# A change to a kernel

A Trainium2 kernel in raw Bass. Each change is traced through the code before it is run; then its result is given, and at the end why.

## The inputs

From the reference program:

~~~python
D_MODEL = 1024
BATCH = 1
SEQ = 512
DEPTH = 2
DEC_BATCH = 8
DEC_SEQ = 1
PAST_LEN = 4096
PAGE_SIZE = 128
N_EVEN = (DEPTH + 1) // 2
N_ODD = DEPTH // 2
D_POOL = D_MODEL // 2
POOL_WINDOWS = (2, 4, 8, 16)
N_POOL_GROUPS = len(POOL_WINDOWS)
POOL_GROUP_DIM = D_POOL // N_POOL_GROUPS
POOL_HIST = max(POOL_WINDOWS) - 1
D_CONV = D_MODEL // 2
CONV_WIDTH = 3
CONV_HIST = CONV_WIDTH - 1
D_IN_EVEN = D_POOL + 3 * D_CONV
D_SGU = D_MODEL
CHUNK = 128
N_SGU_HEADS = 8
SGU_HEAD_DIM = D_SGU // N_SGU_HEADS
N_GROUPS = 4
EXPERTS_PER_GROUP = 4
N_EXPERTS = N_GROUPS * EXPERTS_PER_GROUP
TOP_K = 2
D_EXPERT = 512
EPS = 1e-6
kernel_name = "hybrid_pool_conv_sgu_hmoe_step"
_drawn_inputs = setup_inputs
def setup_inputs(seed: int = 0) -> dict:
    key = jax.random.key(seed)
    ks = jax.random.split(key, 24)
    f32 = jnp.float32
    def nrm(k, shape, scale):
        return jax.random.normal(k, shape, f32) * scale
    return {
        "x_prompt": nrm(ks[0], (BATCH, SEQ, D_MODEL), 1.0),
        "x_sample": nrm(ks[1], (DEC_BATCH, DEC_SEQ, D_MODEL), 1.0),
        "state_pool": nrm(ks[2], (N_EVEN, DEC_BATCH, POOL_HIST, D_POOL), 1.0),
        "state_conv": nrm(ks[3], (N_EVEN, DEC_BATCH, CONV_HIST, D_CONV), 1.0),
        "norm_mix": 1.0 + nrm(ks[4], (DEPTH, D_MODEL), 0.05),
        "w_in_even": nrm(ks[5], (N_EVEN, D_MODEL, D_IN_EVEN), D_MODEL ** -0.5),
        "w_pool": nrm(ks[6], (N_EVEN, N_POOL_GROUPS, POOL_GROUP_DIM, POOL_GROUP_DIM), POOL_GROUP_DIM ** -0.5),
        "pool_scale": 1.0 + nrm(ks[7], (N_EVEN, D_POOL), 0.1),
        "conv_w": nrm(ks[8], (N_EVEN, CONV_WIDTH, D_CONV), CONV_WIDTH ** -0.5),
        "w_out_even": nrm(ks[9], (N_EVEN, D_POOL + D_CONV, D_MODEL), (D_POOL + D_CONV) ** -0.5),
        "w_in_odd": nrm(ks[10], (N_ODD, D_MODEL, 2 * D_SGU), D_MODEL ** -0.5),
        "sgu_norm": 1.0 + nrm(ks[11], (N_ODD, D_SGU), 0.05),
        "w_sgu": nrm(ks[12], (N_ODD, N_SGU_HEADS, CHUNK, CHUNK), CHUNK ** -0.5),
        "b_sgu": 1.0 + nrm(ks[13], (N_ODD, N_SGU_HEADS, CHUNK), 0.1),
        "w_out_odd": nrm(ks[14], (N_ODD, D_SGU, D_MODEL), D_SGU ** -0.5),
        "norm_ffn": 1.0 + nrm(ks[15], (DEPTH, D_MODEL), 0.05),
        "w_router_group": nrm(ks[16], (DEPTH, D_MODEL, N_GROUPS), D_MODEL ** -0.5),
        "b_router_group": nrm(ks[17], (DEPTH, N_GROUPS), 0.01),
        "w_router_expert": nrm(ks[18], (DEPTH, D_MODEL, N_EXPERTS), D_MODEL ** -0.5),
        "b_router_expert": nrm(ks[19], (DEPTH, N_EXPERTS), 0.01),
        "w_gate": nrm(ks[20], (DEPTH, N_EXPERTS, D_MODEL, D_EXPERT), D_MODEL ** -0.5),
        "w_up": nrm(ks[21], (DEPTH, N_EXPERTS, D_MODEL, D_EXPERT), D_MODEL ** -0.5),
        "w_down": nrm(ks[22], (DEPTH, N_EXPERTS, D_EXPERT, D_MODEL), D_EXPERT ** -0.5),
        "norm_final": 1.0 + nrm(ks[23], (D_MODEL,), 0.05),
    }
def setup_inputs(seed=0):
    import zlib
    import numpy as np
    out = dict(_drawn_inputs(seed))
    spreads = {}
    factors = {'b_router_group': 6.733, 'b_router_expert': 4.366}
    for name, (base, spread) in spreads.items():
        noise = np.random.default_rng([zlib.crc32(name.encode()), seed]).standard_normal(out[name].shape)
        drawn = base * np.exp(spread * noise) if base else spread * noise
        out[name] = __import__('jax').numpy.asarray(drawn.astype(out[name].dtype))
    for name, factor in factors.items():
        out[name] = (out[name] * factor).astype(out[name].dtype)
    return out
~~~

## The kernel

This version passes the check below. Parts that the changes do not touch are left out, as marked.

~~~python
from contextlib import ExitStack
import concourse.bass as bass
from concourse import mybir
F32 = mybir.dt.float32
F32R = mybir.dt.float32r
BF16 = mybir.dt.bfloat16
I32 = mybir.dt.int32
U32 = mybir.dt.uint32
ALU = mybir.AluOpType
ACT = mybir.ActivationFunctionType
AX_X = mybir.AxisListType.X
P = 128
D = 1024
SEQ = 512
NS = 8
T = SEQ + NS
PARTS = [(0, 2 * P), (2 * P, T)]
NT = 5
ROWS = [P, P, P, P, NS]
KC = D // P
NG, EPG = 4, 4
NE = NG * EPG
DE = 512
FC = DE // P
PH, CH = 15, 2
WINDOWS = (2, 4, 8, 16)
NH = 8
EPS = 1e-6
MAX_OVER = 8
MAX_BLOCKS = NE + MAX_OVER
TABLE = MAX_BLOCKS + 2
BIG = -3.0e38
def need(eng, sem, count):
    if isinstance(count, int) and count <= 0:
        return
    eng.wait_ge(sem, count)
class Chain:
    def __init__(self, eng, sem):
        self.eng, self.sem, self.n = eng, sem, 0
    def __call__(self, ins):
        self.n += 1
        ins.then_inc(self.sem, 1)
        self.eng.wait_ge(self.sem, self.n)
def trunk(nc, x_prompt, x_sample, state_pool, state_conv, norm_mix, w_in_even, w_pool, pool_scale,
# ... lines 45 to 47 left out
    with ExitStack() as ctx:
        def sb(name, shape, dt=F32):
            return ctx.enter_context(nc.sbuf_tensor(name, shape, dt))
        def sb_split(name, shape):
            offset = (nc.sbuf_base + 31) // 32 * 32
            full = sb(name, shape)
            return full, nc.alloc_sbuf_tensor_at(name + "_r", shape, F32R, offset=offset)
        def sem(name):
            return ctx.enter_context(nc.semaphore(name))
        def dram(name, shape):
            return nc.dram_tensor(name, shape, F32, kind="Internal").ap()
# ... lines 59 to 77 left out
        NV = 9
        vecT = sb("vecT", [P, KC, NV])
        wr = sb("wr", [P, 2, KC, NG + NE])
        br = sb("br", [P, 2, NG + NE])
# ... lines 82 to 89 left out
        rs = sb("rs", [P, 5, NT])
        lg = sb("lg", [P, NT, NG + NE])
# ... lines 92 to 135 left out
        rT = arena_a[:, 0:KC * T].rearrange("p (c t) -> p c t", c=KC)
# ... lines 137 to 152 left out
        xs = arena_c[:, :].rearrange("p (j d) -> p j d", j=NT)
# ... lines 154 to 161 left out
        ps = ctx.enter_context(nc.psum_tensor("ps", [P, 8, 512], F32))
        def bank2(b):
            return ps[:, b:b + 2, :].rearrange("p b n -> p (b n)")
        ld_x = [sem(f"ld_x{j}") for j in range(NT)]
# ... lines 166 to 174 left out
        sq_done, rt_done, rc_done, xs_done = sem("sq_done"), sem("rt_done"), sem("rc_done"), sem("xs_done")
        tr_done, ev_d, ev_a = sem("tr_done"), sem("ev_d"), sem("ev_a")
# ... lines 177 to 182 left out
        wo_done, x_upd = sem("wo_done"), sem("x_upd")
# ... lines 184 to 186 left out
        lg_mm, lg_done = sem("lg_mm"), sem("lg_done")
# ... lines 188 to 197 left out
            moe[l]["ld_x"] = [sem(f"m{l}_ld_x{p}") for p in range(2)]
# ... lines 199 to 202 left out
        QUARTERS = [[2, 3, 0, 1], [2, 3, 0, 1]]
# ... lines 204 to 209 left out
        OUT_ORDER = [[0, 4, 1, 5, 2, 6, 3, 7], list(range(KC))]
        POOL_AFTER, POOL_BANK = [26, 28, 29, 31], [6, 4, 6, 4]
        PRODUCTS = ([(0, m, t) for t in range(2) for m in range(4)]
                    + [(q, m, t) for q in range(1, 4) for m in range(4) for t in range(2)])
        def tok(j):
            return slice(j * P, j * P + ROWS[j])
        def in_cols(w, q):
            return w[0].rearrange("(c p) n -> p c n", p=P)[:, :, q * 512:(q + 1) * 512]
        def as_kn(buf, k):
            return buf[:, 0:4096].rearrange("p (c n) -> p c n", c=k)
        def chunk_of(buf, m):
            return as_kn(buf, KC)[:, :, m * P:(m + 1) * P]
        def piece_of(buf, p):
            return as_kn(buf, KC)[:, 2 * p:2 * p + 2, :]
        def after_products(c):
            return 2 * c - 4
        def expert_view(w, l):
            return w[l].rearrange("e (c p) n -> e p c n", p=P)
        experts = [[expert_view(w, l) for w in (w_gate, w_up, w_down)] for l in range(2)]
        def load_pairs(eng):
            return NE // 2 + eng.value_load(table[0:1, 2 * TABLE:2 * TABLE + 1], min_val=0,
                                            max_val=MAX_OVER // 2)
        def run_blocks(eng, l, body):
            eng.wait_ge(table_ok, l + 1)
            pairs = load_pairs(eng)
            for b in range(3):
                body(b, b % 2, b, False)
            with eng.Fori(2, pairs) as i:
                body(2 * i - 1, 1, i, False)
                body(2 * i, 0, i, False)
            body(2 * pairs - 1, 1, pairs, True)
            return pairs
        def before_same(b, par, i):
            return b // 2 if isinstance(b, int) else (i - 1 if par == 1 else i)
        block = ctx.enter_context(nc.Block())
        def small_loads(sp):
            sp.dma_start(raw_hist, state_pool[0].rearrange("b t c -> (b t) c")).then_inc(ld_hist, 16)
            sp.dma_start(raw_chist, state_conv[0].rearrange("b t c -> (b t) c")).then_inc(ld_hist, 16)
            sp.dma_start(raw_ws, w_sgu[0].rearrange("h t s -> t h s")).then_inc(ld_ws, 16)
            sp.dma_start(wpool_sb[:, :, :], w_pool[0].rearrange("g c d -> c g d")).then_inc(ld_small, 16)
            for l in range(2):
                sp.dma_start(wr[:, l, :, 0:NG], w_rg[l].rearrange("(c p) e -> p c e", p=P)).then_inc(ld_small, 16)
                sp.dma_start(wr[:, l, :, NG:], w_re[l].rearrange("(c p) e -> p c e", p=P)).then_inc(ld_small, 16)
            sp.dma_start(br[:, :, 0:NG], b_rg.partition_broadcast(P)).then_inc(ld_small, 16)
            sp.dma_start(br[:, :, NG:], b_re.partition_broadcast(P)).then_inc(ld_small, 16)
            sp.dma_start(w00[:, :], w_sgu[0, :, 0, 0:1].rearrange("h a -> (h a)").partition_broadcast(NS),
                          allow_slow_non_contiguous=True).then_inc(ld_small, 16)
        @block.sync
        def _(sp):
            xp = x_prompt[0].rearrange("(j p) d -> j p d", p=P)
            for j in range(NT):
                src = xp[j] if j < 4 else x_sample.rearrange("b s d -> (b s) d")
                sp.dma_start(x[0:ROWS[j], j, :], src).then_inc(ld_x[j], 16)
            def projections(l, w_in, w_out):
                def quarter(n):
                    sp.dma_start(as_kn(quarter_buf[n], KC), in_cols(w_in, QUARTERS[l][n])
                                 ).then_inc(ld_in[l][n], 16)
# ... lines 267 to 273 left out
                    for j in range(NT):
                        sp.wait_ge(ld_y[0][j], 32)
                for h in range(2):
                    if l == 1:
                        sp.wait_ge(moe[0]["y_mm"], 2 * pairs - 1 + h)
                    sp.dma_start(as_kn(half_buf[h], KC),
                                 w_out[0].rearrange("(c p) n -> p c n", p=P)[:, :, h * 512:(h + 1) * 512]
                                 ).then_inc(ld_out[l][h], 16)
                for n in range(2, 4):
                    sp.wait_ge(mm_done, 32 * l + 8 * (n - 1))
                    quarter(n)
            def load_weights(l, k, par, src):
                sp.dma_start(as_kn(wbuf[k][par], KC if k < 2 else FC), src).then_inc(ld_w[l][k][par], 16)
            def experts_of(l):
                m = moe[l]
                sp.wait_ge(mm_done, 32 * (l + 1))
                load_weights(l, 1, 0, experts[l][1][0])
                load_weights(l, 0, 1, experts[l][0][1])
                for j in range(NT):
                    sp.wait_ge(xs_done, NT * (2 * l + 1) + j + 1)
                    sp.dma_start(xrows[j * P:j * P + ROWS[j], :], xs[0:ROWS[j], j, :]).then_inc(xs_st, 16)
                sp.wait_ge(wo_done, NT * (l + 1))
                load_weights(l, 0, 0, experts[l][0][0])
                sp.wait_ge(m["ld_x"][1], 16)
                load_weights(l, 2, 0, experts[l][2][0])
                load_weights(l, 1, 1, experts[l][1][1])
                load_weights(l, 2, 1, experts[l][2][1])
                sp.wait_ge(table_ok, l + 1)
                pairs = load_pairs(sp)
                with sp.Fori(1, pairs) as i:
                    for par in range(2):
                        b = 2 * i + par
                        e = sp.value_load(table[0:1, bass.ds(b, 1)], min_val=0, max_val=NE - 1)
                        for k, used in enumerate(("h1_mm", "h3_mm", "y_mm")):
                            sp.wait_ge(m[used], b - 1)
                            load_weights(l, k, par, experts[l][k][bass.ds(e, 1)].rearrange(
                                "a p c n -> (a p) c n"))
                return pairs
            projections(0, w_in_even, w_out_even)
            pairs = experts_of(0)
            projections(1, w_in_odd, w_out_odd)
            experts_of(1)
            yp = y_prompt[0].rearrange("(j p) d -> j p d", p=P)
            for j in range(NT):
                sp.wait_ge(fin_done, j + 1)
                dst = yp[j] if j < 4 else y_sample.rearrange("b s d -> (b s) d")
                sp.dma_start(dst, x[0:ROWS[j], j, :]).then_inc(fin_st, 16)
            sp.wait_ge(fin_st, 16 * NT)
# ... lines 322 to 324 left out
        def _(pool):
# ... lines 326 to 338 left out
            pool.memset(ss[:, :, :], 1.0)
            pool.memset(lg[:, :, :], 0.0)
            pool.iota(pri[:, :], [[-1, 4]], base=4, channel_multiplier=0, **flt)
            pool.iota(eidx[:, :], [[1, NE]], base=0, channel_multiplier=0, **flt)
# ... lines 343 to 352 left out
            pool.sem_inc(consts, 1)
            pool.wait_ge(tr_done, NT)
            step(pool.memset(zeros, 0.0))
            for k in range(NE, MAX_BLOCKS):
# ... lines 357 to 360 left out
            for l in range(2):
# ... lines 362 to 368 left out
                def gather_rows(b, par):
                    pool.wait_ge(m["ids"], b + 1)
                    if not isinstance(b, int):
                        pool.sem_inc(m["turn"], 1)
                    pool.indirect_dma_start(
                        out=xg[par], out_offset=None, in_=xrows[:, :],
                        in_offset=bass.IndirectOffsetOnAxis(ap=ids[:, par:par + 1], axis=0)
                    ).then_inc(m["ld_x"][par], 16)
                pool.wait_ge(xs_st, 16 * NT * (l + 1))
                gather_rows(0, 0)
# ... lines 379 to 381 left out
                def body(b, par, i, last):
                    if not last:
                        pool.wait_ge(m["xT_mm"], b + 1)
                        gather_rows(b + 2, par)
                    if isinstance(b, int) and b == 0:
                        return
                    pool.wait_ge(m["y_d"], b)
                    pool.wait_ge(m["y_a"], b)
                    pool.dma_start(yrows[bass.ds((b - 1) * P, P), :], yo[1 - par]
                                   ).then_inc(m["st_y"][1 - par], 16)
# ... lines 392 to 397 left out
                pool.wait_ge(m["st_y"][1], 16 * pairs)
                pool.wait_ge(m["ld_x"][0], 16 * pairs + 16)
                pool.sem_inc(results_in, 1)
                pool.wait_ge(results_in, l + 1)
                pool.wait_ge(slots_ok, l + 1)
                for j in range(NT):
                    for k in range(2):
                        q = 2 * j + k
                        if q >= 8:
                            pool.wait_ge(y_add, 2 * NT * l + q - 7)
                        pool.indirect_dma_start(
                            out=yg[q % 8][0:ROWS[j], :], out_offset=None, in_=yrows[:, :],
                            in_offset=bass.IndirectOffsetOnAxis(ap=slots[0:ROWS[j], k, j:j + 1],
                                                                axis=0)).then_inc(ld_y[l][j], 16)
        @block.tensor
        def _(pe):
            def transpose_tile(ph, j, src, first_bank):
                for c in range(KC):
                    last = pe.transpose(ps[:, first_bank + c // 4, (c % 4) * P:(c % 4) * P + ROWS[j]],
                                        src[0:ROWS[j], c * P:(c + 1) * P], ident[0:ROWS[j], 0:ROWS[j]])
                return last
            def normed_tile(ph, j):
                n = NT * ph + j
                pe.wait_ge(xs_done, n + 1)
                need(pe, ev_d, n - 1)
                need(pe, ev_a, n - 1)
                if ph % 2:
                    need(pe, lg_done, NT * (ph // 2) + j - 1 if j >= 2 else 0)
                transpose_tile(ph, j, xs[:, j, :], 4 + 2 * (j % 2)).then_inc(tr_done, 1)
            def split_product(out, stationary, moving, chunks=range(KC), before=None):
                terms = [(k, a, b) for k in chunks for a, b in ((0, 0), (0, 1), (1, 0))]
                for i, (k, a, b) in enumerate(terms):
                    if before and i % 3 == 0:
                        before(i // 3)
                    last = pe.matmul(out, stationary[a](k), moving[b](k), start=(i == 0),
                                     stop=(i == len(terms) - 1))
                return last
            def product(l, n):
                q, m, part = PRODUCTS[n]
                t0, t1 = PARTS[part]
                if n in (0, 4):
                    pe.wait_ge(tile_lo, NT * l + (2, NT)[part])
                pe.wait_ge(w_lo, 16 * l + 4 * q + m + 1)
                need(pe, mm_free, 32 * l + n - 3)
                split_product(ps[:, n % 4, 0:t1 - t0],
                              (lambda k: chunk_hi[:, m, k, :], lambda k: chunk_of(quarter_lo[q], m)[:, k, :]),
                              (lambda k: hT_hi[:, k, t0:t1], lambda k: hT_lo[:, k, t0:t1])
                              ).then_inc(mm_done, 1)
            def project_in(l, extra):
                for j in range(NT - 1):
                    normed_tile(2 * l, j)
                if l == 0:
                    pe.wait_ge(vec_e, 2)
                product(l, 0)
                normed_tile(2 * l, NT - 1)
                for n in range(1, 32):
                    product(l, n)
                    extra(n + 1)
            def chunk_ready(n):
                pe.wait_ge(p_lo, n + 1)
            def project_out(l, ready):
                for j in range(NT):
                    ready(j)
                    pair = 2 * (j % 2)
                    need(pe, x_upd, NT * l + j - 1 if j >= 2 else 0)
                    for h in range(2):
                        if j == 0:
                            pe.wait_ge(wo_lo, 8 * l + 7 + h)
                        last = split_product(ps[0:ROWS[j], pair + h, :],
                                             (lambda k: pT_hi[l][k][:, tok(j)], lambda k: pT_r[:, k, tok(j)]),
                                             (lambda k: as_kn(half_hi[h], KC)[:, k, :],
                                              lambda k: as_kn(half_lo[h], KC)[:, k, :]),
                                             OUT_ORDER[l], chunk_ready if l == 0 and j == 0 and h == 0 else None)
                    last.then_inc(wo_done, 1)
                    if j >= 1:
# ... lines 473 to 478 left out
            def router(l, j):
                n = NT * (2 * l + 1) + j
                pe.wait_ge(ev_d, n + 1)
                pe.wait_ge(ev_a, n + 1)
                need(pe, lg_done, NT * l + j)
                for k in range(KC):
                    last = pe.matmul(ps[0:ROWS[j], (4, 6)[j % 2], 0:NG + NE], rT[:, k, tok(j)],
                                     wr[:, l, k, :], start=(k == 0), stop=(k == KC - 1))
                last.then_inc(lg_mm, 1)
            def ranks(l):
                pe.wait_ge(rank_in, l + 1)
                for j in range(NT):
                    for i in range(j + 1):
                        pe.matmul(ps[:, 4, j * NE:(j + 1) * NE], ones_b[:, :] if i < j else before_b[:, :],
                                  pairs_b[:, i, :], start=(i == 0), stop=(i == j), skip_group_check=True)
                for i in range(NT):
                    last = pe.matmul(ps[:, 5, 0:NE], ones_b[:, :], pairs_b[:, i, :], start=(i == 0), stop=(i == NT - 1))
                last.then_inc(rank_mm, 1)
            def experts_blocks(l):
                m = moe[l]
                def rows_T(b, par):
                    pe.wait_ge(m["ld_x"][par], 16 * (before_x + 1))
                    for c in range(KC):
                        last = pe.transpose(ps[:, 5 + c // 4, (c % 4) * P:(c % 4 + 1) * P],
                                            xg[par][:, c * P:(c + 1) * P], ident[:, :])
                    last.then_inc(m["xT_mm"], 1)
                def up(kind, bank, b, par, i, done):
                    pe.wait_ge(ld_w[l][kind][par], 16 * (before_same(b, par, i) + 1))
                    w = as_kn(wbuf[kind][par], KC)
                    for k in range(KC):
                        last = pe.matmul(ps[:, bank, :], xgT[:, k, :], w[:, k, :],
                                         start=(k == 0), stop=(k == KC - 1))
                    last.then_inc(m[done], 1)
                def hidden_T(b):
                    need(pe, m["hid"], b + 1)
                    need(pe, m["hT_e"], b)
                    for c in range(FC):
                        last = pe.transpose(ps[:, 4, c * P:(c + 1) * P], hid[:, c * P:(c + 1) * P], ident[:, :])
                    last.then_inc(m["hT_mm"], 1)
# ... lines 518 to 531 left out
                def down_last(b, n):
                    pe.wait_ge(ld_w[l][2][1], 16 * n)
                    need(pe, m["hT_e"], b + 1)
                    need(pe, m["y_d"], b)
                    need(pe, m["y_a"], b)
                    w = as_kn(wbuf[2][1], FC)
                    for h in range(2):
                        for k in range(FC):
                            last = pe.matmul(ps[:, 2 + h, :], hidT[:, k * P:(k + 1) * P],
                                             w[:, k, h * 512:(h + 1) * 512], start=(k == 0), stop=(k == FC - 1))
                    last.then_inc(m["y_mm"], 1)
                def numbers(b, par):
                    pe.wait_ge(m["onehot"], b + 1)
                    need(pe, m["ids_f"], b)
                    for j in range(NT):
                        last = pe.matmul(ps[:, 7, 4 * par:4 * par + 2], onehot[:, par, j, :], tok_id[:, j, :],
                                         start=(j == 0), stop=(j == NT - 1), skip_group_check=True)
                    last.then_inc(m["id_mm"], 1)
# ... lines 550 to 625 left out
            def ready0(j):
                if j == 0:
                    pe.wait_ge(mm_free, 32)
# ... lines 629 to 631 left out
            def mix(j):
                pe.wait_ge(vn_done, j + 1)
                need(pe, mix_done, j - 1)
                for h in range(NH):
                    rhs = wsT[:, h, :] if j < 4 else wdiag[:, h, :]
                    last = pe.matmul(ps[:, 4 + 2 * (j % 2) + h // 4, (h % 4) * P:(h % 4) * P + ROWS[j]],
                                     xs[0:ROWS[j], j, h * P:(h + 1) * P], rhs, start=True, stop=True,
                                     skip_group_check=True)
                last.then_inc(mix_mm, 1)
            def extra1(n):
                if n == 31:
                    mix(0)
                if 18 <= n < 18 + 2 * NT and n % 2 == 0:
                    j = (n - 18) // 2
                    pe.wait_ge(mm_free, 32 + 16)
                    need(pe, v_cp, j - 1)
                    for c in range(KC):
                        last = pe.transpose(ps[0:ROWS[j], 4 + 2 * (j % 2) + c // 4, (c % 4) * P:(c % 4 + 1) * P],
                                            pT[:, 8 + c, tok(j)], ident[:, :])
                    last.then_inc(vt_done, 1)
# ... lines 652 to 654 left out
            def ready1(j):
                pe.wait_ge(p_lo, 8 + j + 1)
                if j == 0:
                    pe.wait_ge(mm_free, 64)
# ... lines 659 to 662 left out
        def _(act):
# ... lines 664 to 668 left out
            def root(ph, j, src):
                n = NT * ph + j
                r = slice(0, ROWS[j])
                act.activation(junk[r, :], src, ACT.Square, accum_out=ss[r, ph, j:j + 1]).then_inc(sq_done, 1)
                act.wait_ge(sq_done, n + 1)
                act.activation(rt[r, ph, j:j + 1], ss[r, ph, j:j + 1], ACT.Sqrt, bias=eps[r, :], scale=1.0 / D
                               ).then_inc(rt_done, 1)
            def evacuate(ph, j, dst):
                n = NT * ph + j
                row = (0, 2, 1, 3)[ph]
                act.wait_ge(tr_done, n + 1)
                for c in range(4, KC):
                    last = act.activation(dst[:, c, tok(j)],
                                          ps[:, 5 + 2 * (j % 2), (c - 4) * P:(c - 4) * P + ROWS[j]],
                                          ACT.Copy, scale=vecT[:, c, row:row + 1])
                last.then_inc(ev_a, 1)
            def hi_tile(l, j):
                ph = 2 * l
                act.wait_ge(ev_d, NT * ph + j + 1)
                act.wait_ge(ev_a, NT * ph + j + 1)
                act.copy(hT_hi[:, :, tok(j)], hT[:, :, tok(j)]).then_inc(tile_hi, 1)
            def hi_chunk(l, c):
                q, m = c // 4, c % 4
                act.wait_ge(ld_in[l][q], 16)
                act.copy(chunk_hi[:, m, :, :], chunk_of(quarter_buf[q], m)).then_inc(w_hi, 1)
            def hi_piece(l, h, p):
                act.wait_ge(ld_out[l][h], 16)
                act.copy(piece_of(half_hi[h], p), piece_of(half_buf[h], p)).then_inc(wo_hi, 1)
            def pooled(g):
                act.wait_ge(pool_mm, g + 1)
                for dst, done in ((pT_hi[0][g], p_hi), (pT[:, g, :], ya_done)):
                    for h, (t0, t1) in enumerate(PARTS):
                        last = act.activation(dst[:, t0:t1], ps[:, POOL_BANK[g] + h, 0:t1 - t0],
                                              ACT.Copy, scale=vecT[:, g, 5:6])
                    last.then_inc(done, 1)
            def convolved_hi(g):
                act.wait_ge(yb_done, g + 1)
                act.copy(pT_hi[0][4 + g], pT[:, 4 + g, :]).then_inc(p_hi, 1)
# ... lines 707 to 736 left out
            def v_square(j):
                r = slice(0, ROWS[j])
                act.wait_ge(v_cp, j + 1)
                need(act, v_sq, j)
                act.activation(junk[r, :], xs[r, j, :], ACT.Square, accum_out=ss[r, 4, j:j + 1]).then_inc(v_sq, 1)
            def exponentials(l):
                act.wait_ge(ex_in, l + 1)
                act.activation(ex[:, :, :], ex[:, :, :], ACT.Exp).then_inc(ex_out, 1)
            def experts_blocks(l):
                m = moe[l]
                row = 2 + l
                def rows_T(b):
                    need(act, m["xT_mm"], b + 1)
                    for c in range(4, KC):
                        last = act.activation(xgT[:, c, :], ps[:, 6, (c - 4) * P:(c - 3) * P], ACT.Copy,
                                              scale=vecT[:, c, row:row + 1])
                    last.then_inc(m["xT_a"], 1)
                def result(b, par, stored):
                    act.wait_ge(m["y_mm"], b + 1)
                    need(act, m["st_y"][par], 16 * stored)
                    act.copy(yo[par][:, 512:1024], ps[:, 3, :]).then_inc(m["y_a"], 1)
                def hi_down(b, par, n):
                    act.wait_ge(ld_w[l][2][par], 16 * n)
                    need(act, m["y_mm"], b)
                    act.copy(down_hi, wbuf[2][par][:, :]).then_inc(m["dn_hi"], 1)
                act.wait_ge(xs_st, 16 * NT * (l + 1))
                rows_T(0)
                def body(b, par, i, last):
                    if not (isinstance(b, int) and b == 0):
                        hi_down(b - 1, 1 - par, (b + 1) // 2 if isinstance(b, int) else i)
                    act.wait_ge(m["h1_mm"], b + 1)
                    need(act, m["hid"], b)
                    act.activation(act_g, ps[:, 0, :], ACT.Silu).then_inc(m["silu"], 1)
                    if not last:
                        act.wait_ge(m["h3_mm"], b + 1)
                        rows_T(b + 1)
                    if not (isinstance(b, int) and b == 0):
                        result(b - 1, 1 - par, (b - 1) // 2 if isinstance(b, int) else i - 1)
                pairs = run_blocks(act, l, body)
                result(2 * pairs - 1, 1, pairs - 1)
            for j in range(NT):
                act.wait_ge(ld_x[j], 16)
                if j == 0:
                    act.wait_ge(consts, 1)
# ... lines 781 to 783 left out
                if j >= 1:
                    evacuate(0, j - 1, hT)
                    hi_tile(0, j - 1)
                if j >= 2:
                    hi_chunk(0, j - 2)
            evacuate(0, NT - 1, hT)
            hi_tile(0, NT - 1)
            hi_chunk(0, 3)
            for l in range(2):
                take_projection(l, ACT.Copy if l == 0 else ACT.Gelu_apprx_tanh)
                if l == 0:
                    convolved_hi(3)
# ... lines 796 to 799 left out
                    act.dma_start(pool_s[0, :, PH - 1, :], ost_u[PH:PH + NS, :]).then_inc(out_st, 16)
                else:
                    for j in range(NT):
                        act.wait_ge(mix_done, j + 1)
                        act.copy(hT_lo[:, :, tok(j)], pT[:, 0:8, tok(j)]).then_inc(p_hi, 1)
                    act.wait_ge(vn_done, NT)
                    act.dma_start(v_p[0, 0], xs[:, 3, :]).then_inc(out_st, 16)
                    act.dma_start(v_s[0].rearrange("b s d -> (b s) d"), xs[0:NS, 4, :]).then_inc(out_st, 16)
                ph = 2 * l + 1
                for j in range(NT):
                    act.wait_ge(x_upd, NT * l + j + 1)
                    root(ph, j, x[0:ROWS[j], j, :])
                    if j >= 1:
                        evacuate(ph, j - 1, rT)
                evacuate(ph, NT - 1, rT)
                exponentials(l)
                experts_blocks(l)
                if l == 0:
                    for j in range(NT):
                        act.wait_ge(y_add, 2 * (j + 1))
                        root(2, j, x[0:ROWS[j], j, :])
                        if j >= 1:
                            evacuate(2, j - 1, hT)
                            hi_tile(1, j - 1)
                        if j >= 2:
                            hi_chunk(1, j - 2)
                    evacuate(2, NT - 1, hT)
                    hi_tile(1, NT - 1)
                    hi_chunk(1, 3)
            for j in range(NT):
                r = slice(0, ROWS[j])
                act.wait_ge(y_add, 2 * NT + 2 * (j + 1))
                act.activation(junk[r, :], x[r, j, :], ACT.Square, accum_out=ss[r, 4, j:j + 1]).then_inc(v_sq, 1)
                act.wait_ge(v_sq, NT + j + 1)
                act.activation(rt[r, 4, j:j + 1], ss[r, 4, j:j + 1], ACT.Sqrt, bias=eps[r, :], scale=1.0 / D
                               ).then_inc(v_rt, 1)
        @block.vector
        def _(dve):
            step = Chain(dve, dve_step)
            def scale_rows(ph, j):
                n = NT * ph + j
                r = slice(0, ROWS[j])
                dve.wait_ge(rt_done, n + 1)
                dve.reciprocal(rs[r, ph, j:j + 1], rt[r, ph, j:j + 1]).then_inc(rc_done, 1)
                dve.wait_ge(rc_done, n + 1)
                dve.tensor_scalar(xs[r, j, :], x[r, j, :], rs[r, ph, j:j + 1], None, ALU.mult
                                  ).then_inc(xs_done, 1)
            def gain(row, n):
                return vecT[:, 0:4, row:row + 1].to_broadcast([P, 4, n])
            def evacuate(ph, j, dst):
                n = NT * ph + j
                row = (0, 2, 1, 3)[ph]
                dve.wait_ge(tr_done, n + 1)
                src = ps[:, 4 + 2 * (j % 2), :].rearrange("p (c t) -> p c t", c=4)[:, :, 0:ROWS[j]]
                dve.tensor_tensor(dst[:, 0:4, tok(j)], src, gain(row, ROWS[j]), ALU.mult).then_inc(ev_d, 1)
            def bc(ap, shape):
                return ap.to_broadcast(shape)
            def first_best(src, top, onehot):
                s = [P, 5 * NT, 4]
                step(dve.tensor_reduce(top, src, AX_X, ALU.max))
                step(dve.tensor_tensor(eq[:, :, :], src, bc(top.unsqueeze(2), s), ALU.is_equal))
                step(dve.tensor_tensor(eq[:, :, :], eq[:, :, :], bc(pri[:, :].unsqueeze(1), s), ALU.mult))
                step(dve.tensor_reduce(best[:, 2, :], eq[:, :, :], AX_X, ALU.max))
                step(dve.tensor_tensor(onehot, eq[:, :, :], bc(best[:, 2, :].unsqueeze(2), s), ALU.is_equal))
            def one_hot(l, b, par, e=None):
                m = moe[l]
                need(dve, m["id_mm"], b - 1)
                s = [P, NT, P]
                if e is None:
                    e, first = b, 0.0
                else:
                    first = table_f[:, bass.ds(TABLE + b, 1)]
                dve.scalar_tensor_tensor(out=onehot[:, par, :, :], in0=bc(rank1[:, :, bass.ds(e, 1)], s),
                                         scalar=first, in1=bc(count1[:, :].unsqueeze(1), s),
                                         op0=ALU.subtract, op1=ALU.is_equal).then_inc(m["onehot"], 1)
            def token_numbers(l, b, par):
                m = moe[l]
                dve.wait_ge(m["id_mm"], b + 1)
                need(dve, m["xT_mm"], b - 1)
                dve.tensor_reduce(ids_f[:, par:par + 1], ps[:, 7, 4 * par:4 * par + 2], AX_X, ALU.add
                                  ).then_inc(m["ids_f"], 1)
                dve.wait_ge(m["ids_f"], b + 1)
                dve.tensor_copy(ids[:, par:par + 1], ids_f[:, par:par + 1]).then_inc(m["ids"], 1)
            def rows_T(l, b):
                m = moe[l]
                need(dve, m["xT_mm"], b + 1)
                src = ps[:, 5, :].rearrange("p (c s) -> p c s", c=4)
                dve.tensor_tensor(xgT[:, 0:4, :], src, gain(2 + l, P), ALU.mult).then_inc(m["xT_d"], 1)
            def route(l):
# ... lines 889 to 897 left out
                for k in range(2):
                    step(dve.tensor_tensor(sel[:, k, :, :].rearrange("p t (g j) -> p t g j", g=NG),
                                           bc(goh[:, :, :].unsqueeze(3), s16), oh[:, k, :, 1:5, :], ALU.mult))
                dve.tensor_tensor(pairs_b[:, :, :], sel[:, 0, :, :], sel[:, 1, :, :], ALU.add).then_inc(rank_in, 1)
                tops = [best[:, k, :].rearrange("p (t a) -> p t a", t=NT) for k in range(2)]
                step(dve.tensor_tensor(ex[:, :, 0:NG], lg[:, :, 0:NG], bc(tops[0][:, :, 0:1], [P, NT, NG]),
# ... lines 904 to 967 left out
            def experts_blocks(l):
                m = moe[l]
                def hidden_T(b, split=True):
                    dve.wait_ge(m["hT_mm"], b + 1)
                    need(dve, m["y_mm"], b)
                    if not split:
                        dve.tensor_copy(hidT, ps[:, 4, :]).then_inc(m["hT_e"], 1)
                        return
                    dve.tensor_copy(hidT_hi, ps[:, 4, :]).then_inc(m["hT_hi"], 1)
                    dve.wait_ge(m["hT_hi"], b + 1)
                    dve.tensor_tensor(hidT_lo, ps[:, 4, :], hidT_hi.bitcast(F32), ALU.subtract
                                      ).then_inc(m["hT_e"], 1)
                def lo_down(b, par):
                    dve.wait_ge(m["dn_hi"], b + 1)
                    low(wbuf_r[2][par][:, :], wbuf[2][par][:, :], down_hi, m["dn_lo"])
                def result(b, par, stored):
                    dve.wait_ge(m["y_mm"], b + 1)
                    need(dve, m["st_y"][par], 16 * stored)
                    dve.tensor_copy(yo[par][:, 0:512], ps[:, 2, :]).then_inc(m["y_d"], 1)
                def body(b, par, i, last):
                    first = isinstance(b, int) and b == 0
                    if not first:
                        lo_down(b - 1, 1 - par)
                        hidden_T(b - 1)
                    dve.wait_ge(m["silu"], b + 1)
                    dve.wait_ge(m["h3_mm"], b + 1)
                    need(dve, m["hT_mm"], b)
                    dve.tensor_tensor(hid, act_g, ps[:, 1, :], ALU.mult).then_inc(m["hid"], 1)
                    if not last:
                        rows_T(l, b + 1)
                        token_numbers(l, b + 2, par)
                    if not first:
                        result(b - 1, 1 - par, (b - 1) // 2 if isinstance(b, int) else i - 1)
                    if not last:
                        e = dve.value_load(table[0:1, bass.ds(b + 3, 1)], min_val=0, max_val=NE - 1)
                        one_hot(l, b + 3, 1 - par, e)
                pairs = run_blocks(dve, l, body)
                hidden_T(2 * pairs - 1, split=False)
                result(2 * pairs - 1, 1, pairs - 1)
            def combine(l, j):
                r = slice(0, ROWS[j])
                dve.wait_ge(ld_y[l][j], 32)
                for k in range(2):
                    n = 2 * NT * l + 2 * j + k
                    if k:
                        dve.wait_ge(y_add, n)
                    dve.scalar_tensor_tensor(out=x[r, j, :], in0=yg[(2 * j + k) % 8][r, :],
                                             scalar=gates[r, k, j:j + 1], in1=x[r, j, :],
                                             op0=ALU.mult, op1=ALU.add).then_inc(y_add, 1)
            def add_projection(l, j):
                r = slice(0, ROWS[j])
                dve.wait_ge(wo_done, NT * l + j + 1)
                dve.tensor_tensor(x[r, j, :], x[r, j, :], bank2(2 * (j % 2))[r, :], ALU.add).then_inc(x_upd, 1)
            def logits(l, j):
                r = slice(0, ROWS[j])
                dve.wait_ge(lg_mm, NT * l + j + 1)
                dve.tensor_tensor(lg[r, j, :], ps[r, (4, 6)[j % 2], 0:NG + NE], br[r, l, :], ALU.add
                                  ).then_inc(lg_done, 1)
            def after_projection(l):
                ph = 2 * l + 1
                for j in range(NT):
                    add_projection(l, j)
                    scale_rows(ph, j)
                    if j >= 1:
                        evacuate(ph, j - 1, rT)
                    if j >= 2:
                        logits(l, j - 2)
                evacuate(ph, NT - 1, rT)
                logits(l, NT - 2)
                logits(l, NT - 1)
                dve.wait_ge(lg_done, NT * (l + 1))
                route(l)
            def low(value_r, value, hi, done):
                dve.tensor_tensor(value_r, value, hi.bitcast(F32), ALU.subtract).then_inc(done, 1)
            def lo_tile(l, j):
                dve.wait_ge(tile_hi, NT * l + j + 1)
                low(hT_lo[:, :, tok(j)], hT[:, :, tok(j)], hT_hi[:, :, tok(j)], tile_lo)
            def lo_chunk(l, c):
                q, m = c // 4, c % 4
                dve.wait_ge(w_hi, 16 * l + c + 1)
                low(chunk_of(quarter_lo[q], m), chunk_of(quarter_buf[q], m), chunk_hi[:, m, :, :], w_lo)
            def lo_pieces(l, p):
                for h in range(2):
                    dve.wait_ge(wo_hi, 8 * l + 2 * p + h + 1)
                    low(piece_of(half_lo[h], p), piece_of(half_buf[h], p), piece_of(half_hi[h], p), wo_lo)
            dve.wait_ge(consts, 1)
# ... lines 1054 to 1058 left out
            for j in range(NT):
                dve.wait_ge(ld_x[j], 16)
                scale_rows(0, j)
                if j >= 1:
                    if j == 1:
                        dve.wait_ge(vec_e, 2)
                    evacuate(0, j - 1, hT)
                if j >= 2:
                    lo_tile(0, j - 2)
                if j >= 3:
                    lo_chunk(0, j - 3)
            lo_tile(0, NT - 2)
            evacuate(0, NT - 1, hT)
            lo_chunk(0, 2)
            lo_tile(0, NT - 1)
            lo_chunk(0, 3)
            dve.wait_ge(vec_t, 2)
            step(dve.tensor_copy(histT.rearrange("p g b t -> p (g b t)"), ps[:, 4, 0:4 * NS * PH]))
# ... lines 1077 to 1082 left out
            step(dve.tensor_tensor(wdiag[:, :, :], bc(ident[0:NS, 0:NS].unsqueeze(1), [NS, NH, NS]),
                                   bc(w00[:, :].unsqueeze(2), [NS, NH, NS]), ALU.mult))
            lo_chunk(0, 4)
            step(dve.memset(rcnt[:, :, :], 1.0))
            for g, win in enumerate(WINDOWS):
# ... lines 1088 to 1093 left out
            for c in range(5, 8):
                lo_chunk(0, c)
            for g in range(4):
                if g:
                    lo_chunk(0, 7 + g)
                dve.wait_ge(mm_free, 8 + 2 * g + 2)
                z, acc = pT[:, 12 + g, :], pT[:, 8 + g, :]
# ... lines 1101 to 1104 left out
                for k, back in ((1, 1), (0, 2)):
                    step(dve.scalar_tensor_tensor(out=acc[:, back:SEQ], in0=z[:, 0:SEQ - back], scalar=cw[k],
                                                  in1=acc[:, back:SEQ], op0=ALU.mult, op1=ALU.add))
                    step(dve.scalar_tensor_tensor(out=acc[:, SEQ:T], in0=chistT[:, g, :, k], scalar=cw[k],
                                                  in1=acc[:, SEQ:T], op0=ALU.mult, op1=ALU.add))
            for g, win in enumerate(WINDOWS):
                lo_chunk(0, 11 + g)
                dve.wait_ge(mm_free, 16 + 2 * g + 2)
                u = pT[:, g, :]
                cur, nxt = sumA, sumB
                step(dve.tensor_copy(cur[:, 16:17], u[:, 0:1]))
                step(dve.tensor_tensor(cur[:, 17:16 + SEQ], u[:, 1:SEQ], u[:, 0:SEQ - 1], ALU.add))
                for k in range(1, g + 1):
                    back = 2 ** k
                    step(dve.tensor_tensor(nxt[:, 16:16 + SEQ], cur[:, 16:16 + SEQ],
                                           cur[:, 16 - back:16 + SEQ - back], ALU.add))
                    cur, nxt = nxt, cur
                step(dve.scalar_tensor_tensor(out=dif[:, g, 16:SEQ], in0=cur[:, 32:16 + SEQ], scalar=1.0 / win,
                                              in1=u[:, 16:SEQ], op0=ALU.mult, op1=ALU.subtract))
                step(dve.tensor_tensor(head[:, g, :], cur[:, 16:32], rcnt[:, g, :], ALU.mult))
                step(dve.tensor_tensor(dif[:, g, 0:16], head[:, g, :], u[:, 0:16], ALU.subtract))
                step(dve.tensor_reduce(hs[:, g, :], histT[:, g, :, PH - win + 1:PH], AX_X, ALU.add))
                step(dve.tensor_tensor(hs2[:, g, :], hs[:, g, :], u[:, SEQ:T], ALU.add))
                dve.scalar_tensor_tensor(out=dif[:, g, SEQ:T], in0=hs2[:, g, :], scalar=1.0 / win,
                                         in1=u[:, SEQ:T], op0=ALU.mult, op1=ALU.subtract).then_inc(dif_done, 1)
            lo_chunk(0, 15)
            for g in range(4):
                dve.wait_ge(mm_free, 24 + 2 * g + 2)
                dve.tensor_tensor(pT[:, 4 + g, :], pT[:, 4 + g, :], pT[:, 8 + g, :], ALU.mult).then_inc(yb_done, 1)
                lo_pieces(0, g)
                for n, c in ((2 * g, g), (2 * g + 1, 4 + g)):
                    dve.wait_ge(p_hi, n + 1)
                    if c < 4:
                        dve.wait_ge(ya_done, g + 1)
                    low(pT_r[:, c, :], pT[:, c, :], pT_hi[0][c], p_lo)
            dve.wait_ge(out_st, 16 * 4)
            dve.wait_ge(tails, 16 * MAX_OVER)
            after_projection(0)
            experts_blocks(0)
            for j in range(NT):
                combine(0, j)
                if j >= 1:
                    scale_rows(2, j - 1)
                if j >= 2:
                    evacuate(2, j - 2, hT)
                if j >= 3:
                    lo_tile(1, j - 3)
                    lo_chunk(1, j - 3)
            scale_rows(2, NT - 1)
            evacuate(2, NT - 2, hT)
            lo_tile(1, NT - 3)
            lo_tile(1, NT - 2)
            evacuate(2, NT - 1, hT)
            lo_chunk(1, 2)
            lo_tile(1, NT - 1)
            for c in range(3, 11):
                lo_chunk(1, c)
            for j in range(NT):
                r = slice(0, ROWS[j])
                lo_chunk(1, 11 + j)
                dve.wait_ge(vt_done, j + 1)
                dve.tensor_copy(xs[r, j, :], bank2(4 + 2 * (j % 2))[r, :]).then_inc(v_cp, 1)
            for p in range(2):
                lo_pieces(1, p)
            dve.wait_ge(v_rt, 1)
            step(dve.reciprocal(rs[:, 4, :], rt[:, 4, :]))
            dve.wait_ge(ld_g[0], 16)
            for j in range(NT):
                r = slice(0, ROWS[j])
                dve.scalar_tensor_tensor(out=xs[r, j, :], in0=xs[r, j, :], scalar=rs[r, 4, j:j + 1],
                                         in1=g_sgu[r, :], op0=ALU.mult, op1=ALU.mult).then_inc(vn_done, 1)
            lo_pieces(1, 2)
            dve.wait_ge(ld_g[1], 16)
            def lo_mixed(j):
                dve.wait_ge(p_hi, 8 + j + 1)
                low(pT_r[:, 0:8, tok(j)], pT[:, 0:8, tok(j)], hT_lo[:, :, tok(j)], p_lo)
            for j in range(NT):
                dve.wait_ge(mix_mm, j + 1)
                n = ROWS[j]
                mixed = ps[:, 4 + 2 * (j % 2):6 + 2 * (j % 2), :].rearrange("p b (h t) -> p (b h) t", h=4)[:, :, 0:n]
                bias = b_bc if j < 4 else bc(b_bc[:, :, 0:1], [P, NH, n])
                mx = arena_a[:, 8 * T + (j % 2) * 1024:8 * T + (j % 2 + 1) * 1024].rearrange(
                    "p (h t) -> p h t", h=NH)[:, :, 0:n]
                step(dve.tensor_tensor(mx, mixed, bias, ALU.add))
                if j == 0:
                    lo_pieces(1, 3)
# ... lines 1191 to 1199 left out
            def finish(j):
                r = slice(0, ROWS[j])
                dve.wait_ge(v_rt, 1 + j + 1)
                step(dve.reciprocal(rs[r, 4, j:j + 1], rt[r, 4, j:j + 1]))
                dve.scalar_tensor_tensor(out=x[r, j, :], in0=x[r, j, :], scalar=rs[r, 4, j:j + 1],
                                         in1=g_fin[r, :], op0=ALU.mult, op1=ALU.mult).then_inc(fin_done, 1)
            for j in range(NT):
# ... lines 1207 to 1210 left out
_INS = ["x_prompt", "x_sample", "state_pool", "state_conv", "norm_mix", "w_in_even", "w_pool", "pool_scale",
# ... lines 1212 to 1214 left out
_OUTS = [(1, 512, 1024), (8, 1, 1024), (1, 1, 15, 512), (1, 8, 15, 512), (1, 1, 2, 512), (1, 8, 2, 512),
         (1, 1, 128, 1024), (1, 8, 1, 1024)]
def kernel(**inputs):
# ... lines 1218 to 1223 left out
    for name in _INS:
        a = _np.ascontiguousarray(inputs[name])
        arrays[f"in_{name}"] = a
        args.append(nc.dram_tensor(f"in_{name}", a.shape, _mybir.dt.from_np(a.dtype), kind="ExternalInput").ap())
    for i, shape in enumerate(_OUTS):
        args.append(nc.dram_tensor(f"out_{i}", shape, _mybir.dt.float32, kind="ExternalOutput").ap())
# ... lines 1230 to 1233 left out
~~~

## The check

Each version is built for the chip and then run in the instruction-level simulator with its race detector on. The run must end, and the outputs must be finite and agree with the reference within bounds. A version can fail by a data race, a semaphore race, a deadlock, NaN or inf, wrong values, a read of memory that it has not written, or a refusal by the build. The simulator fills memory that was never written with NaN and refuses most reads of bytes that still belong to an earlier tile.

## Change 1, to the kernel above

~~~diff
--- before.py
+++ after.py
@@ -289,12 +289,14 @@
                 sp.wait_ge(mm_done, 32 * (l + 1))
                 load_weights(l, 1, 0, experts[l][1][0])
                 load_weights(l, 0, 1, experts[l][0][1])
-                for j in range(NT):
+                def store_tokens(j):
                     sp.wait_ge(xs_done, NT * (2 * l + 1) + j + 1)
                     sp.dma_start(xrows[j * P:j * P + ROWS[j], :], xs[0:ROWS[j], j, :]).then_inc(xs_st, 16)
+                for j in range(NT - 1):
+                    store_tokens(j)
                 sp.wait_ge(wo_done, NT * (l + 1))
                 load_weights(l, 0, 0, experts[l][0][0])
-                sp.wait_ge(m["ld_x"][1], 16)
+                store_tokens(NT - 1)
                 load_weights(l, 2, 0, experts[l][2][0])
                 load_weights(l, 1, 1, experts[l][1][1])
                 load_weights(l, 2, 1, experts[l][2][1])
@@ -418,12 +420,15 @@
                 return last
             def normed_tile(ph, j):
                 n = NT * ph + j
-                pe.wait_ge(xs_done, n + 1)
+                if ph % 2:
+                    pe.wait_ge(x_upd, NT * (ph // 2) + j + 1)
+                else:
+                    pe.wait_ge(xs_done, n + 1)
                 need(pe, ev_d, n - 1)
                 need(pe, ev_a, n - 1)
                 if ph % 2:
                     need(pe, lg_done, NT * (ph // 2) + j - 1 if j >= 2 else 0)
-                transpose_tile(ph, j, xs[:, j, :], 4 + 2 * (j % 2)).then_inc(tr_done, 1)
+                transpose_tile(ph, j, (xs, x)[ph % 2][:, j, :], 4 + 2 * (j % 2)).then_inc(tr_done, 1)
             def split_product(out, stationary, moving, chunks=range(KC), before=None):
                 terms = [(k, a, b) for k in chunks for a, b in ((0, 0), (0, 1), (1, 0))]
                 for i, (k, a, b) in enumerate(terms):
@@ -815,17 +820,16 @@
                 exponentials(l)
                 experts_blocks(l)
                 if l == 0:
+                    for c in range(4):
+                        hi_chunk(1, c)
                     for j in range(NT):
                         act.wait_ge(y_add, 2 * (j + 1))
                         root(2, j, x[0:ROWS[j], j, :])
                         if j >= 1:
                             evacuate(2, j - 1, hT)
                             hi_tile(1, j - 1)
-                        if j >= 2:
-                            hi_chunk(1, j - 2)
                     evacuate(2, NT - 1, hT)
                     hi_tile(1, NT - 1)
-                    hi_chunk(1, 3)
             for j in range(NT):
                 r = slice(0, ROWS[j])
                 act.wait_ge(y_add, 2 * NT + 2 * (j + 1))
@@ -1021,18 +1025,20 @@
             def logits(l, j):
                 r = slice(0, ROWS[j])
                 dve.wait_ge(lg_mm, NT * l + j + 1)
-                dve.tensor_tensor(lg[r, j, :], ps[r, (4, 6)[j % 2], 0:NG + NE], br[r, l, :], ALU.add
-                                  ).then_inc(lg_done, 1)
+                dve.scalar_tensor_tensor(out=lg[r, j, :], in0=ps[r, (4, 6)[j % 2], 0:NG + NE],
+                                         scalar=rs[r, 2 * l + 1, j:j + 1], in1=br[r, l, :],
+                                         op0=ALU.mult, op1=ALU.add).then_inc(lg_done, 1)
             def after_projection(l):
                 ph = 2 * l + 1
                 for j in range(NT):
                     add_projection(l, j)
-                    scale_rows(ph, j)
                     if j >= 1:
                         evacuate(ph, j - 1, rT)
+                    if j == NT - 1:
+                        evacuate(ph, j, rT)
+                    scale_rows(ph, j)
                     if j >= 2:
                         logits(l, j - 2)
-                evacuate(ph, NT - 1, rT)
                 logits(l, NT - 2)
                 logits(l, NT - 1)
                 dve.wait_ge(lg_done, NT * (l + 1))
@@ -1141,6 +1147,8 @@
             dve.wait_ge(tails, 16 * MAX_OVER)
             after_projection(0)
             experts_blocks(0)
+            for c in range(4):
+                lo_chunk(1, c)
             for j in range(NT):
                 combine(0, j)
                 if j >= 1:
@@ -1149,15 +1157,13 @@
                     evacuate(2, j - 2, hT)
                 if j >= 3:
                     lo_tile(1, j - 3)
-                    lo_chunk(1, j - 3)
             scale_rows(2, NT - 1)
             evacuate(2, NT - 2, hT)
             lo_tile(1, NT - 3)
             lo_tile(1, NT - 2)
             evacuate(2, NT - 1, hT)
-            lo_chunk(1, 2)
             lo_tile(1, NT - 1)
-            for c in range(3, 11):
+            for c in range(4, 11):
                 lo_chunk(1, c)
             for j in range(NT):
                 r = slice(0, ROWS[j])
~~~

### Trace

1. The diff, hunk by hunk.
- SP, `experts_of`: the stores of `xs` to `xrows` (waiting on `xs_done`, incrementing `xs_st`) are split. Tiles 0..3 go first. Tile 4 moves after the `wbuf[0][0]` load and replaces `sp.wait_ge(m["ld_x"][1], 16)`.
- PE, `normed_tile`: for odd `ph` the wait becomes `x_upd` and the source becomes `x`. Banks 4..7 and `tr_done` are unchanged.
- ACT, end of layer 0: `hi_chunk(1, 0..3)` moves ahead of the `root(2, j)` loop. It touches `chunk_hi`, `ld_in[1][0]` and `w_hi`.
- DVE, `logits`: now a `scalar_tensor_tensor` with scalar `rs[r, 2l+1, j]`, on bank 4 or 6.
- DVE, `after_projection`: `evacuate(ph, j-1)` now precedes `scale_rows(ph, j)`. At j = 4, `evacuate(ph, 4)` comes inside the loop, before `scale_rows` and before `logits(l, 2)`.
- DVE, layer boundary: `lo_chunk(1, 0..3)` moves before `combine(0, 0)`.

2. Arithmetic of the router. Before, `rT` held the transpose of `x*rs`, times gain. Now it holds the transpose of `x`, times gain. The factor `rs` is per token, and `logits` has tokens on partitions, so `lg = ps * rs + br` gives the same value. `row = (0, 2, 1, 3)[ph]` is untouched. `rs` is `[P, 5, NT]`, and the index 2l+1 is 1 or 3, the `ph` that `scale_rows` writes. Only `router` is printed as reading `rT`. The values agree.

3. Legality of the new operands. `scalar_tensor_tensor` takes one PSUM tensor (`ps`), one SBUF tensor (`br`) and a `[P, 1]` fp32 pointer scalar. That is one PSUM tensor input, within the Trainium skill's PSUM limit for VectorE. All start at partition 0. `x` is fp32 and `pe.transpose` reads it from SBUF with `ident`, as it read `xs`. Nothing is refused here.

4. Is `rs` written and visible before `logits` reads it? `scale_rows` writes `rs` with `.then_inc(rc_done, 1)` followed by `dve.wait_ge(rc_done, n + 1)`. Tile 2's logits come after tile 2's `scale_rows`, and tile 4's come after the loop. The `rc_done` wait closes it.

5. Is `x` ready for PE? `add_projection` ends in `.then_inc(x_upd, 1)`, and PE waits `x_upd >= NT*l + j + 1`. The next writer of `x` is `combine`, far behind DVE's wait on `tr_done` for the same tile. Both directions are ordered.

6. `after_projection(0)`, first trips. Here `ph` = 1 and n = 5 + j.
- j = 0: add tile 0 (`x_upd` 1), scale tile 0.
- j = 1: add tile 1, then evacuate tile 0, waiting `tr_done >= 6`. PE's `normed_tile(1, 0)` has n = 5 and needs `x_upd >= 1`, `ev_d >= 4`, `ev_a >= 4`. The five evacuations of phase 0 supply the last two. `lg_done` is not needed for j < 2.
- j = 2: add tile 2, evacuate tile 1 (`tr_done >= 7`), scale tile 2, `logits(0, 0)`; `lg_done` becomes 1.

7. Middle trip, j = 3. DVE adds tile 3, then `evacuate(1, 2)` waits `tr_done >= 8`. PE's `normed_tile(1, 2)` runs `need(pe, lg_done, NT * (ph // 2) + j - 1 if j >= 2 else 0)`, which is 0 + 2 - 1 = 1. That was reached in trip j = 2. DVE goes on to `logits(0, 1)` and `lg_done` becomes 2. The calls inside `project_out` are partly left out, but these counts come from printed helper bodies.

8. Last trip, j = 4. DVE runs `add_projection(0, 4)`, then `evacuate(1, 3)`, waiting `tr_done >= 9`. `normed_tile(1, 3)` needs `lg_done >= 2`, which holds. Next comes the new `if j == NT - 1: evacuate(ph, j, rT)`. Its first line, `dve.wait_ge(tr_done, n + 1)`, has n = 9 and so waits for 10.

9. Who supplies the tenth `tr_done`? The only printed increment is at the end of `normed_tile`, one per tile: five in phase 0, five in phase 1. The tenth is `normed_tile(1, 4)`. Its waits are `x_upd >= 5` (met), `ev_d >= 8`, `ev_a >= 8` and `need(pe, lg_done, 0 + 4 - 1)`, that is `lg_done >= 3`.

10. Can `lg_done` be 3 by then? It is incremented only in `logits`. DVE has issued `logits(0, 0)` in trip 2 and `logits(0, 1)` in trip 3, which makes 2. The third, `logits(0, 2)`, is the `if j >= 2: logits(l, j - 2)` of trip 4, and now stands after the `evacuate(ph, 4, rT)` on the same engine. DVE waits for `tr_done` 10, PE waits for `lg_done` 3, and DVE cannot reach the instruction that gives 3. That is a cycle with no third party.

11. Does the old order confirm the reading? There, trip 4 ran `logits(0, 2)` before the loop ended, and `evacuate(ph, NT - 1, rT)` came after it. So `lg_done` reached 3 without `tr_done` 10. The wait guards bank 4: tile 4's transposes write banks 4 and 5, and the logits of tile 2 sit in bank 4. The diff leaves that `need` unchanged.

12. Could an unseen PE line break the cycle? The unseen part of `project_out` can only choose when `normed_tile(1, 4)` is called; the wait sits inside it. ACT's `evacuate(1, 4)` also waits for `tr_done` 10 and adds nothing to `lg_done`.

13. SP hunk. The removed `ld_x[1]` wait implied that all `xs` stores had finished. Now tile 4's store needs `xs_done >= 10`, and `wbuf[2][0]`, `wbuf[1][1]`, `wbuf[2][1]` load right behind it without waiting on `xs_st`. Whether any of these overlaps `arena_c` or `rT` is in lines left out. `xs_done` 10 comes from `scale_rows(1, 4)`, which sits behind the blocked evacuation, so those loads are never issued in this run.

14. Layer-boundary hunks. ACT and DVE now wait for `ld_in[1][0]` before `combine(0, 0)`. Whether SP issues that quarter ahead of its `ld_y` waits is in left-out lines. The point lies after step 10's stop and cannot be met first.

15. Weighing. The router algebra, the operands and the `x` ordering hold. The cycle of step 10 arises in layer 0 on every schedule, since each side is an in-order queue blocked on the other's later instruction. The weight loads and chunk reordering are only possible faults, and later ones. The forecast is a deadlock in the first `after_projection`, with DVE at `tr_done >= 10` and PE at `lg_done >= 3`.

Verdict before the run: it deadlocks (chance of passing: 3 in 100).

### Result

The version deadlocked.

~~~text
DeadlockException: Deadlock detected!
simulate(): machine quiescent with 39 timeline(s) still parked — deadlock:
  core 0 I-1946: parked on SemWait { wait: SyncWait { sync_type: semaphore, id: 179, ant_name: Some("lg_done"), wait_mode: sem_ge_imm, wait_value: Some(3), wait_reg: None }, receive_overhead_ns: 29 }
  core 0 I-348: parked on SemWait { wait: SyncWait { sync_type: semaphore, id: 185, ant_name: Some("xs_st"), wait_mode: sem_ge_imm, wait_value: Some(80), wait_reg: None }, receive_overhead_ns: 8 }
  core 0 I-4555: parked on SemWait { wait: SyncWait { sync_type: semaphore, id: 146, ant_name: Some("tr_done"), wait_mode: sem_ge_imm, wait_value: Some(10), wait_reg: None }, receive_overhead_ns: 8 }
[cut]
~~~

## Trying a fix

Step 10 found it: `I-4555` is DVE's `tr_done` wait for 10, `I-1946` PE's `lg_done` wait for 3. `xs_st` 80 waits behind them; the message is cut. `logits(l, 2)` must precede `evacuate(ph, 4, rT)`, which can still precede `scale_rows(ph, 4)`.

~~~diff
--- before.py
+++ after.py
@@ -1036,7 +1036,8 @@
                         evacuate(ph, j - 1, rT)
                     if j == NT - 1:
+                        logits(l, j - 2)
                         evacuate(ph, j, rT)
                     scale_rows(ph, j)
-                    if j >= 2:
+                    if 2 <= j < NT - 1:
                         logits(l, j - 2)
                 logits(l, NT - 2)
~~~

Tile 2's `rs` is ready and `evacuate(1, 2)` is done, so its logits can bring `lg_done` to 3 before DVE waits for `tr_done` 10. Each tile still gets one logits call, in order, and layer 1 is mended alike. The left-out router call likely stands before `normed_tile(1, 4)`, as the passing order needed. The larger risk is hidden: the weight loads without the `ld_x[1]` wait, or the early `hi_chunk` and `lo_chunk` calls, may meet an overlap or a wait cycle. Chance of passing: 72 in 100.

The patched version passed the check.

The patched version passed: the cycle is gone and the tile 4 evacuation still precedes `scale_rows(ph, 4)`. This cures the fault: in the last trip `logits(l, 2)` no longer stands behind the wait for `tr_done` 10, and nothing of the change is given up. The message names no engine, so `I-4555` need not be DVE's wait: ACT's `evacuate(1, 4)` waits for `tr_done` 10 as well. That leaves the cause as it is, since both waits need PE's tenth `tr_done`. The router call of tile 2 is in left-out lines, but its place follows from the kernel that passed: there `normed_tile(1, 4)` waited for `lg_done` 3, which needs `lg_mm` 3, so on PE's in-order queue that call must come first. The dropped `ld_x[1]` wait and the chunk moves were not tested alone, and the patched version was not run on a chip.

## Why change 1 failed

The rule: a wait may not stand, on its own engine, ahead of an increment that the wait's supplier needs. PE's `need` in `normed_tile` guards bank 4, where tile 2's logits are read before tile 4's transposes overwrite them. Before the change, `evacuate(ph, NT - 1, rT)` after the loop kept DVE's `tr_done` 10 wait behind `logits(l, 2)`, so PE's `need` could be met. The Trainium skill's page on debugging hangs lists unsatisfiable semaphore waits as a cause, so a chip would hang too (not run).

The trace in hindsight. The forecast of a deadlock was right, and steps 8 to 10 decided it. Step 12 touched the unseen part of `project_out`, but rested on the wait inside the printed `normed_tile`.

Steps 13 and 14 left two doubts on left-out lines: the weight loads no longer behind `ld_x[1]`, and the chunk work before `combine(0, 0)`. The patched version keeps both changes and passed, so neither fails in the simulator. That says nothing of the chip.

To carry over. When a wait on another engine's count is moved earlier in an in-order stream, list the waits of the instruction that supplies that count, and check that none needs an increment now standing behind the moved wait, above all in the last loop trip.
